# A change to a kernel

A Trainium2 kernel in raw Bass for eight cores. Each change is traced through the code before it is run; then its result is given, and at the end why.

## The inputs

From the reference program:

~~~python
D_MODEL = 4096
BATCH = 4
SEQ = 2048
DEPTH = 1
MIX_WIDTH = D_MODEL
HEAD_DIM = 128
CONV_WIDTH = MIX_WIDTH // 2
GMLP_WIDTH = MIX_WIDTH - CONV_WIDTH
CONV_GROUPS = CONV_WIDTH // HEAD_DIM
GMLP_HEADS = GMLP_WIDTH // HEAD_DIM
CONV_K = 3
CHUNK = 128
D_FF = 4 * D_MODEL
IN_PROJ_WIDTH = 3 * CONV_WIDTH + 2 * GMLP_WIDTH
EPS = 1e-5
kernel_name = "hybrid_shortconv_gmlp_block"
def setup_inputs(seed: int = 0) -> dict:
    key = jax.random.key(seed)
    ks = jax.random.split(key, 13)
    f32 = jnp.float32
    x = jax.random.normal(ks[0], (BATCH, SEQ, D_MODEL), f32)
    mix_norm_g = 1.0 + 0.02 * jax.random.normal(ks[1], (DEPTH, D_MODEL), f32)
    w_in = jax.random.normal(ks[2], (DEPTH, D_MODEL, IN_PROJ_WIDTH), f32) * D_MODEL ** -0.5
    conv_w = jax.random.normal(ks[3], (DEPTH, CONV_K, CONV_WIDTH), f32) * CONV_K ** -0.5
    spatial_w = jax.random.normal(ks[4], (DEPTH, GMLP_HEADS, CHUNK, CHUNK), f32) * (0.5 * CHUNK ** -0.5)
    spatial_b = 1.0 + 0.02 * jax.random.normal(ks[5], (DEPTH, GMLP_HEADS, CHUNK), f32)
    conv_out_norm_g = 1.0 + 0.02 * jax.random.normal(ks[6], (DEPTH, CONV_WIDTH), f32)
    gmlp_out_norm_g = 1.0 + 0.02 * jax.random.normal(ks[7], (DEPTH, GMLP_WIDTH), f32)
    w_out = jax.random.normal(ks[8], (DEPTH, MIX_WIDTH, D_MODEL), f32) * MIX_WIDTH ** -0.5
    mlp_norm_g = 1.0 + 0.02 * jax.random.normal(ks[9], (DEPTH, D_MODEL), f32)
    w_up = jax.random.normal(ks[10], (DEPTH, D_MODEL, D_FF), f32) * D_MODEL ** -0.5
    w_down = jax.random.normal(ks[11], (DEPTH, D_FF, D_MODEL), f32) * D_FF ** -0.5
    final_norm_g = 1.0 + 0.02 * jax.random.normal(ks[12], (D_MODEL,), f32)
    return {"x": x, "mix_norm_g": mix_norm_g, "w_in": w_in, "conv_w": conv_w,
            "spatial_w": spatial_w, "spatial_b": spatial_b,
            "conv_out_norm_g": conv_out_norm_g, "gmlp_out_norm_g": gmlp_out_norm_g,
            "w_out": w_out, "mlp_norm_g": mlp_norm_g, "w_up": w_up, "w_down": w_down,
            "final_norm_g": final_norm_g}
~~~

## The kernel

This version passes the check below. Parts that the changes do not touch are left out, as marked.

~~~python
import numpy as np
from contextlib import ExitStack
import concourse.bass as bass
import concourse.mybir as mybir
from concourse.bass_utils import run_bass_kernel_spmd
F32 = mybir.dt.float32
BF16 = mybir.dt.bfloat16
AF = mybir.ActivationFunctionType
ALU = mybir.AluOpType
AXX = mybir.AxisListType.X
D = 4096
TOK = 1024
NT = 8
KC = 32
CW = 2048
DFF = 16384
EPS = 1e-5
NP = DFF // 256
KN = 6
NK = 10
NPP = NP - KN * NK
NPL = 2 * NPP
NPAR = 112
NWARM = 44
XTW = TOK + 2
NQ = 2 * NK
LASTQ = 2 * NQ - 1
KBX = [(0, 4), (4, 8), (8, 16), (16, 24), (24, 32)]
XS = [(0, 4), (4, 8), (8, 12), (12, 14)]
UP_FIRST = (5, 2, 6, 1, 3, 4, 7)
UP_ORDER = (1, 6, 7, 5, 2, 3, 4)
OPS = (3, 5, 4, 2, 1, 6, 7)
ORDER = (0, 1, 4, 5, 2, 3, 6, 7)
class Steps:
    def __init__(self, nc, es, known):
        self.nc, self.es, self.known = nc, es, known
        self.sems, self.count, self.seen = {}, {}, {}
    def sem(self, name):
        if name not in self.sems:
            self.sems[name] = self.es.enter_context(self.nc.semaphore(name))
            self.count[name] = 0
        return self.sems[name]
    def one(self, name, *key, by=1):
        s = self.sem(name)
        self.count[name] += by
        assert (name, key) not in self.seen, (name, key)
        self.seen[name, key] = self.count[name]
        return s, by
    def dma(self, name, *key):
        return self.one(name, *key, by=16)
    def at(self, name, *key):
        s = self.sem(name)
        return s, self.known[name, key] if self.known else 1
# ... lines 54 to 60 left out
    def spatial(hd):
        return [(("s", hd, h), ("dve_in", "bias", hd, h)) for h in range(2)]
# ... lines 63 to 91 left out
        for half in (1, 0):
# ... lines 93 to 106 left out
        for half in range(2):
# ... lines 108 to 111 left out
GROUPS = psum_groups()
BANK = {k: i % 8 for i, (k, _) in enumerate(GROUPS)}
BANK_FREE = {GROUPS[i][0]: GROUPS[i - 8][1] for i in range(8, len(GROUPS))}
def build(known):
    nc = bass.Bass("TRN2", target_bir_lowering=False)
    dt_in = lambda n, s: nc.dram_tensor(n, s, F32, kind="ExternalInput").ap()
# ... lines 118 to 130 left out
    w_d = dt_in("w_d", [NK * 16, 128, KN * 512])
    w_pl = dt_in("w_pl", [8, 128, NPL * 512])
    out = nc.dram_tensor("out", [TOK, D], F32, kind="ExternalOutput").ap()
    h_d = nc.dram_tensor("h_d", [8, 128, 4096], F32).ap()
    hh_d = nc.dram_tensor("hh_d", [4, 128, 4096], F32).ap()
    a7_d = [[nc.dram_tensor("a7_d%d_%d" % (k, h), [128, 7 * KN * 256], BF16).ap() for h in range(2)]
            for k in range(NK)]
    m_d = [[nc.dram_tensor("m_d%d_%d" % (i, j), [128, 2048], F32).ap() for j in range(4)] for i in range(2)]
    al_d = nc.dram_tensor("al_d", [NPL, 128, TOK], BF16).ap()
    with ExitStack() as es:
        sb = lambda n, s, d: es.enter_context(nc.sbuf_tensor(n, s, d))
        st = Steps(nc, es, known)
        one, dma, at = st.one, st.dma, st.at
        AB_BYTES = 65536 + KC * XTW * 2
        T_BYTES = 46 * 1024
        AB = sb("AB", [128, AB_BYTES // 4], F32)
        TT = sb("TT", [128, T_BYTES // 4], F32)
        WS = sb("ws", [128, 8192], F32)
# ... lines 149 to 152 left out
        ps = [es.enter_context(nc.psum_tensor("ps%d" % i, [128, 512], F32)) for i in range(8)]
        def view(t, lo, n, dt=F32):
            ap = t[:, lo // 4:(lo + n * (4 if dt == F32 else 2) + 3) // 4]
            return ap if dt == F32 else ap.bitcast(dt)[:, 0:n]
        slots = [view(WS, i * 8192, 4096, BF16) for i in range(4)] + \
                [view(TT, 16384 + i * 8192, 4096, BF16) for i in range(2)]
        yT = view(AB, 0, 32768, BF16).rearrange("p (c t) -> p c t", t=TOK)
        XT = view(AB, 65536, KC * XTW, BF16).rearrange("p (c t) -> p c t", t=XTW)
        X2 = view(AB, 65536, 32768, BF16).rearrange("p (c t) -> p c t", t=TOK)
# ... lines 162 to 199 left out
        a21 = view(TT, 13312, 512, BF16)
        ah = [view(t_, lo, 7 * KN * 256, BF16) for t_, lo in ((TT, 11264), (AB, 12288))]
        ah3 = [a.rearrange("p (o i t) -> p o i t", i=KN, t=256) for a in ah]
        AH_CUT = [slice(0, 4 * KN * 256), slice(4 * KN * 256, 7 * KN * 256)]
        W_AT = [[(AB, lo) for lo in (0, 6144, 33792, 39936, 46080, 52224, 58368)],
                [(TT, 32768), (TT, 38912)] + [(WS, 6144 * i) for i in range(5)]]
        wdb = [[view(t_, lo, KN * 512, BF16) for t_, lo in W_AT[s]] for s in range(2)]
        wop = [{3: w[0], 5: w[1], 2: w[2], 4: w[3], 1: w[4], 6: w[5], 7: w[6]} for w in wdb]
        AL_AT = [[(WS, 2048 * i) for i in range(NPL)],
                 [(AB, lo) for lo in (58368, 60416, 62464, 8192, 10240)] + [(TT, 45056), (WS, 30720), (TT, 8192)]]
        al = [[view(t_, lo, TOK, BF16) for t_, lo in p] for p in AL_AT]
        PL_AT = [[(TT, 24576), (TT, 16384), (WS, 16384), (WS, 24576)],
                 [(AB, lo) for lo in (0, 33792, 41984, 50176)]]
        wpl = [[view(t_, lo, NPL * 512, BF16) for t_, lo in p] for p in PL_AT]
        mg = view(TT, 0, 2048)
        mgt = [mg[:, i * 512:(i + 1) * 512] for i in range(4)]
        hs = view(TT, 8192, 512)
        junk2 = view(AB, 64512, 512, BF16)
        gf1 = [view(TT, 45056, 512), view(WS, 30720, 512)]
        hu = [view(TT, 0, 1024), view(TT, 4096, 1024)]
        gf2 = view(TT, 11264, 2048)
        HH_AT = [(TT, 19456), (AB, 12288), (AB, 20480), (WS, 0), (WS, 8192), (WS, 16384), (TT, 32768)]
        hh = [view(t_, lo, 2048).rearrange("p (b c) -> p b c", c=512) for t_, lo in HH_AT]
        g1 = pcol[:, 0:32]
        ga = pcol[:, 32:48]
        gb = pcol[:, 48:64]
# ... lines 226 to 241 left out
        def slot_of(i):
            if i >= UP0:
                p = (i - UP0) // 2
                return (p % 3 if p < NP - 4 else p % 2) * 2 + i % 2
            return i % 4
        half_cols = lambda h: slice(h * 512, (h + 1) * 512)
        pcs = lambda p: slice(p * 342, (p + 1) * 342)
        def blk(Q):
            return Q // 2 if Q < NQ else 2 * NK - 1 - Q // 2
        def at_acc(b, t):
            return acc[:, b, t, :]
        def turn_done(db):
            return [at("turn%d" % t, db) for t in range(NT)]
        def acc_of(dl, m, tp):
            return {3: (2 * dl + 1, tp), 5: (2 * dl + 1, tp), 4: (2 * dl, tp + 4), 2: (2 * dl, tp + 4),
                    1: (2 * dl + 1, tp + 4), 6: (2 * dl + 1, tp + 4), 7: (2 * dl, tp)}[m]
        def mend_tiles(j):
            g, odd = j // 2, j % 2
            dl, tp = g // 4, g % 4
            return dl, tp, [(0, tp + 4, 1), (1, tp + 4, 3)] if odd else [(1, tp, 2), (0, tp, 0)]
        FQ = [(b, t0) for dl in range(2) for half in range(2) for t0 in (2 * half, 2 * half + 4)
              for b in (2 * dl, 2 * dl + 1)]
        def sync_program(e):
            for k in range(4):
                e.dma_start(out=xst[k], in_=xT[k]).then_inc(*dma("x%d" % k, k))
                e.dma_start(out=fst[1][:, half_cols(k)], in_=w_kq[0][:, half_cols(k)]).then_inc(*dma("w0a%d" % k))
            e.dma_start(out=fst[0], in_=w_kq[0][:, 2048:4096]).then_inc(*dma("w0b"))
            for k in (4, 5):
                e.dma_start(out=xst[k], in_=xT[k]).then_inc(*dma("x%d" % k, k))
            def bias_load(hd):
                e.dma_start(out=biasb[hd % 2], in_=sp_b[hd].partition_broadcast(128)).then_inc(
                    *dma("bias%d" % (hd % 2), hd))
# ... lines 274 to 279 left out
            def x_load(db):
                e.dma_start(out=xr[db % 2], in_=x[:, db * 512:(db + 1) * 512].rearrange(
                    "(t p) c -> p t c", p=128)).then_inc(*dma("xr%d" % (db % 2), db))
                e.dma_start(out=g2b[db % 2], in_=g2r[db * 512:(db + 1) * 512].partition_broadcast(128)).then_inc(
                    *dma("g2b%d" % (db % 2), db))
            def turn(db, t):
                e.wait_ge(*at("dve_out", "x2", db, t))
                e.dma_start_transpose(out=X2[:, db * 4:db * 4 + 4, t * 128:(t + 1) * 128], in_=x2t[t]).then_inc(
                    *dma("turn%d" % t, db))
# ... lines 289 to 292 left out
            for db in range(8):
# ... lines 294 to 300 left out
                e.wait_ge(*at("dve_out", "o", db, 0, 7))
                e.dma_start(out=h_d[db].rearrange("p (t c) -> p t c", c=512), in_=xr[db % 2]).then_inc(
                    *dma("h_store%d" % (db % 2), db))
            def store_plain(p):
                quad = {11: A7[1], 22: A7[2], 12: A7[5], 21: A7[6]} if p % 2 else \
                    {11: A7[3], 22: A7[4], 12: a12, 21: a21}
                e.wait_ge(*at("act_up", "q11", p))
                for i, (n, c, h) in enumerate(((11, 0, 0), (21, 0, 1), (12, 1, 0), (22, 1, 1))):
                    if p > 0:
                        e.wait_ge(*at("al_st%d" % i, p - 1))
                    e.dma_start(out=al_d[2 * p + c][:, half_cols(h)], in_=quad[n]).then_inc(*dma("al_st%d" % i, p))
            def store_seven(p):
                k, i = divmod(p - NPP, KN)
                e.wait_ge(*at("dve_up", "a7", p, 7))
                for h in range(2):
                    src = at7_last if p == NP - 1 else at7
                    e.dma_start(out=a7_d[k][h].rearrange("p (o i t) -> p o i t", i=KN, t=256)[:, :, i, :],
                                in_=src[:, :, h * 256:(h + 1) * 256]).then_inc(
                        *dma("a7_last%d" % h if p == NP - 1 else "a7_st%d" % h, p))
            def half_load(h, k, n):
                for c in range(2):
                    if n > 0:
                        e.wait_ge(*at("pe_dn", "m", n, h, (2, 7)[c], 1))
                    e.dma_start(out=ah[h][:, AH_CUT[c]], in_=a7_d[k][h][:, AH_CUT[c]]).then_inc(
                        *dma("ah%d" % (2 * h + c), n))
            for p in range(NP):
                if p == NP - 2:
# ... lines 328 to 330 left out
                    e.dma_start(out=view(WS, 0, NPL * 1024, BF16).rearrange("p (c t) -> p c t", t=TOK),
                                in_=al_d.rearrange("c p t -> p c t")).then_inc(*dma("al", 0))
                if p < NPP:
                    store_plain(p)
# ... lines 335 to 340 left out
            store_seven(NP - 1)
            e.wait_ge(*at("pe_dn", "p22", 0, 3))
            half_load(0, 0, 0)
            for h in range(2):
                e.wait_ge(*at("a7_last%d" % h, NP - 1))
            def hh_load(i):
                t = ORDER[i]
                e.dma_start(out=hh[i % 7], in_=hh_d[:, :, t * 512:(t + 1) * 512].rearrange("b p c -> p b c")).then_inc(
                    *dma("hh%d" % (i % 7), i))
            for Q in range(1, LASTQ - 1, 2):
                if Q != NQ - 1:
                    for h in range(2):
                        half_load(h, blk(Q + 1), Q)
            e.wait_ge(*at("pe_dn", "m", LASTQ - 1, 1, 7, 1))
            e.wait_ge(*at("dve_dn", "mend_g", 15, 1))
            for c in range(NPL):
                e.dma_start(out=al[1][c], in_=al_d[c]).then_inc(*dma("al", 1 + c))
            e.wait_ge(*at("pe_dn", "m", LASTQ, 0, 7, 1))
            e.dma_start(out=gf2, in_=fin_g[2048:4096].partition_broadcast(128)).then_inc(*dma("gf2"))
            for i in range(2):
                e.wait_ge(*at("hh_st%d" % i, 15))
            hh_load(0)
            e.wait_ge(*at("pe_dn", "m", LASTQ, 1, 7, 1))
            for i in range(1, 7):
                hh_load(i)
            def store(t, c0, src):
                w = src.shape[1] * src.shape[2]
                first = (t, c0) == (ORDER[0], 0)
                e.dma_start(out=out[t * 128:(t + 1) * 128, c0:c0 + w].rearrange("p (b c) -> p b c", c=512),
                            in_=src).then_inc(*dma("out_first" if first else "out", t, c0))
# ... lines 371 to 391 left out
        def pool_program(e):
            def w_load(i):
                e.dma_start(out=slots[slot_of(i)], in_=order[i]).then_inc(*dma("slot%d" % slot_of(i), i))
            def first_x(k):
                if k >= 8:
                    e.wait_ge(*at("act_in", "x_sq", k - 8))
                e.dma_start(out=xst[k % 8], in_=xT[k]).then_inc(*dma("xp%d" % (k % 8), k))
            def first_half(i):
                e.dma_start(out=slots[1][:, i * 2048:(i + 1) * 2048], in_=w_kq[1][:, i * 2048:(i + 1) * 2048]).then_inc(
                    *dma("w1%s" % "vu"[i]))
# ... lines 402 to 443 left out
            def pair_load(p):
                for f in range(2):
                    i = UP0 + 2 * p + f
                    old = p - 3 if p < NP - 2 else p - 2
                    if old == 0:
                        e.wait_ge(*at("pe_up", "up", 0, 7))
                    elif old > 0:
                        e.wait_ge(*at("pe_up", "up", old, (3, 4)[f]))
                    w_load(i)
            e.wait_ge(*at("h_store1", 7))
            e.wait_ge(*at("act_out", "sq", 7, 7))
            e.wait_ge(*at("dve_out", "x2", 7, 7))
            for p in range(2, NP - 2):
                pair_load(p)
            def plain_load(n, b):
                e.dma_start(out=wpl[n][b], in_=w_pl[4 * n + b]).then_inc(*dma("wpl%d" % b, n))
            e.wait_ge(*at("pe_up", "up", NP - 5, 4))
            plain_load(0, 1)
            plain_load(0, 0)
            pair_load(NP - 2)
            pair_load(NP - 1)
            def wd_load(Q):
                n, k, dl = Q // NQ, blk(Q), Q % 2
                for j in (0, 2, 1, 3):
                    if Q >= 2:
                        e.wait_ge(*at("pe_dn", "m", Q - 2, 1, (3, 5, 2, 4)[j], 1))
                    elif Q == 1 and j >= 2:
                        e.wait_ge(*at("pe_dn", "p22", 1, 3))
                    e.dma_start(out=wdb[Q % 2][j], in_=w_d[k * 16 + (2 * n + dl) * 4 + j]).then_inc(
                        *dma("wd%d_%d" % (Q % 2, j), Q))
            e.wait_ge(*at("pe_up", "up", NP - 1, 6))
            wd_load(0)
            e.wait_ge(*at("pe_up", "up", NP - 1, 4))
            plain_load(0, 3)
            plain_load(0, 2)
            def untangle(dl, half):
                for tp in (2 * half, 2 * half + 1):
                    e.wait_ge(*at("dve_dn", "acc", LASTQ - 1 + dl, half, 7, tp % 2))
                    t12, t21, t11, t22 = at_acc(2 * dl + 1, tp), at_acc(2 * dl, tp + 4), at_acc(2 * dl, tp), \
                        at_acc(2 * dl + 1, tp + 4)
                    e.tensor_tensor(out=t11, in0=t11, in1=t12, op=ALU.subtract).then_inc(*one("pool_dn", 11, dl, tp))
                    e.tensor_tensor(out=t21, in0=t21, in1=t12, op=ALU.subtract).then_inc(*one("pool_dn", 21, dl, tp))
                    e.wait_ge(*at("pool_dn", 21, dl, tp))
                    e.tensor_tensor(out=t22, in0=t22, in1=t21, op=ALU.subtract).then_inc(*one("pool_dn", 22, dl, tp))
            for Q in range(LASTQ):
                if Q % 2 == 0 and Q not in (0, NQ):
                    e.wait_ge(*at("ah1", Q - 1))
                wd_load(Q + 1)
            untangle(0, 0)
            e.wait_ge(*at("pe_dn", "m", LASTQ - 1, 1, 7, 1))
            for b in range(4):
                plain_load(1, b)
            untangle(0, 1)
            untangle(1, 0)
            untangle(1, 1)
            e.wait_ge(*at("gf2"))
            for t in ORDER:
                e.wait_ge(*at("act_dn", "last", t, 1))
# ... lines 502 to 504 left out
        def act_program(e):
# ... lines 506 to 518 left out
            def root(dst, src, width, bias, *key):
                e.activation(out=dst, in_=src, func=AF.Sqrt, scale=1.0 / width, bias=bias).then_inc(*one(*key))
            def u_gelu(hd, p):
                g = gu[hd % 4][:, half_cols(p)]
                e.wait_ge(*at("dve_in", "u", hd, p))
                e.activation(out=g, in_=g, func=AF.Gelu_apprx_tanh).then_inc(*one("act_in", "u", hd, p))
            def v_gelu(n, t, src):
                e.activation(out=gv[:, t, :], in_=src, func=AF.Gelu_apprx_tanh, scale=inv8[:, t:t + 1]).then_inc(
                    *one("act_in", "v", n, t))
            def spatial(hd):
                for h in range(2):
                    e.wait_ge(*at("dve_in", "gate", hd, h))
                    if hd > 0:
                        e.wait_ge(*at("dve_in", "ysq", hd - 1, h))
                    e.activation(out=sq[h], in_=tb[h], func=AF.Square).then_inc(*one("act_in", "ysq", hd, h))
                    e.activation(out=yT[:, 16 + hd, half_cols(h)], in_=tb[h], func=AF.Copy,
                                 scale=gb[:, hd:hd + 1]).then_inc(*one("act_in", "y", hd, h))
# ... lines 536 to 584 left out
            def copy(src, dst, *key):
                e.activation(out=dst, in_=src, func=AF.Copy).then_inc(*one("act_up", *key))
            def relu(src, dst, *key):
                e.activation(out=dst, in_=src, func=AF.Relu).then_inc(*one("act_up", *key))
            def square(src, dst, *key):
                e.activation(out=dst, in_=src, func=AF.Square).then_inc(*one("act_up", *key))
            def quads(p):
                if p < NPP and p % 2:
                    return {11: A7[1], 22: A7[2], 12: A7[5], 21: A7[6]}
                a = A7_LAST if p == NP - 1 else A7
                return {11: a[3], 22: a[4], 12: a12, 21: a21}
# ... lines 596 to 607 left out
            for p in range(1, NP):
                A, B, C = [ps[BANK[n, p]][:] for n in "ABC"]
# ... lines 610 to 645 left out
            def spill(dl, half):
                for tp in (2 * half, 2 * half + 1):
                    e.wait_ge(*at("dve_dn", "acc", NQ - 2 + dl, half, 7, tp % 2))
                    e.dma_start(out=m_d[dl][tp].rearrange("p (b t c) -> p b t c", b=2, c=512),
                                in_=acc[:, 2 * dl:2 * dl + 2, tp:tp + 5:4, :]).then_inc(*dma("md%d" % (4 * dl + tp)))
            def hs_load(j, n):
                dl, tp, tiles = mend_tiles(j)
                b, t = 2 * dl + tiles[n][0], tiles[n][1]
                if n or j:
                    e.wait_ge(*at("dve_dn", "mend_h", *((j, 0) if n else (j - 1, 1))))
                e.dma_start(out=hs, in_=h_d[b][:, t * 512:(t + 1) * 512]).then_inc(*dma("hs", j, n))
            def mend_load(j):
                dl, tp, tiles = mend_tiles(j)
                if j % 8 == 0:
                    for b in (2 * dl, 2 * dl + 1):
                        if j:
                            e.wait_ge(*at("dve_dn", "mend_g", j - 1, 1))
                        e.dma_start(out=gf1[b % 2], in_=fin_g[b * 512:(b + 1) * 512].partition_broadcast(128)).then_inc(
                            *dma("gf1_%d" % (b % 2), j))
                if j % 2 == 0:
                    for n in range(2):
                        if j > 0:
                            e.wait_ge(*at("hh_st%d" % n, j - 1))
                    e.wait_ge(*at("md%d" % (4 * dl + tp)))
                    e.dma_start(out=mg, in_=m_d[dl][tp]).then_inc(*dma("mg", j))
                hs_load(j, 0)
            def mend(j):
                dl, tp, tiles = mend_tiles(j)
                for n, (bo, t, i) in enumerate(tiles):
# ... lines 675 to 680 left out
                    if n == 0:
                        hs_load(j, 1)
                    e.wait_ge(*at("dve_dn", "mend_g", j, n))
                    e.dma_start(out=hh_d[b][:, t * 512:(t + 1) * 512], in_=mgt[i]).then_inc(*dma("hh_st%d" % n, j))
            def h_load(i):
                b, t0 = FQ[i]
                if i >= 2:
                    e.wait_ge(*at("dve_dn", "fold", i - 2, 1))
                e.dma_start(out=hu[i % 2], in_=h_d[4 + b][:, t0 * 512:(t0 + 2) * 512]).then_inc(*dma("hu%d" % (i % 2), i))
            for Q in (NQ - 2, NQ - 1):
                spill(Q % 2, 0)
                spill(Q % 2, 1)
            mend_load(0)
            for j in range(16):
                mend(j)
                if j < 15:
                    mend_load(j + 1)
            for n in range(2):
                e.wait_ge(*at("hh_st%d" % n, 15))
            for i in range(10):
                h_load(i)
            def finish(t):
                i = ORDER.index(t)
                e.wait_ge(*at("dve_dn", "inv", t))
                e.wait_ge(*at("hh%d" % (i % 7), i))
                e.activation(out=hh[i % 7], in_=hh[i % 7], func=AF.Copy, scale=fin8[:, t:t + 1]).then_inc(
                    *one("act_dn", "x", t))
                e.wait_ge(*at("pool_dn", "g", t))
                v = acc[:, 0:2, t, :]
                e.activation(out=v, in_=v, func=AF.Copy, scale=fin8[:, t:t + 1]).then_inc(*one("act_dn", "low", t))
            junk_free = ("act_dn", "mend", 15, 1)
            for i, (t, b) in enumerate([(t, b) for t in ORDER for b in range(4)]):
                if i in (0, 1, 4, 5, 8, 9):
                    h_load(10 + 2 * (i // 4) + i % 4)
                e.wait_ge(*at("dve_dn", "last", t, b))
                e.wait_ge(*at(*junk_free))
                junk_free = ("act_dn", "last", t, b)
                e.activation(out=junk2, in_=at_acc(b, t), func=AF.Square,
                             accum_out=statp[:, t * 8 + 4 + b:t * 8 + 5 + b]).then_inc(*one("act_dn", "last", t, b))
                u = ORDER[i // 4 - 1]
                if b == 1 and i > 4:
                    e.wait_ge(*at("dve_dn", "sum", u))
                    root(fin8[:, u:u + 1], fin8[:, u:u + 1], D, EPS, "act_dn", "root", u)
                if b == 2 and i > 4:
                    finish(u)
            t = NT - 1
# ... lines 727 to 736 left out
        def dve_program(e):
            def add(dst, a, b, key, op=ALU.add):
                e.tensor_tensor(out=dst, in0=a, in1=b, op=op).then_inc(*one(*key))
# ... lines 740 to 776 left out
            def u_scale(hd, p, src):
                e.tensor_tensor(out=gu[hd % 4][:, half_cols(p)], in0=src, in1=inv_bc[:, 2 + p * 512:514 + p * 512],
                                op=ALU.mult).then_inc(*one("dve_in", "u", hd, p))
            def u_piece(hd, p):
                e.wait_ge(*at("pe_in", "u", hd, p))
                if p == 0:
                    e.wait_ge(*at("dve_in", "gate", hd - 4, 1))
                u_scale(hd, p, ps[BANK["u", hd, p]][:])
# ... lines 785 to 862 left out
            def x2_scale(db, t):
                if db > 0:
                    e.wait_ge(*at("turn%d" % t, db - 1))
                e.scalar_tensor_tensor(out=x2t[t], in0=xr[db % 2][:, t, :], scalar=guard[:, t:t + 1], in1=g2b[db % 2],
                                       op0=ALU.mult, op1=ALU.mult).then_inc(*one("dve_out", "x2", db, t))
            def x_sum(n, i0, i1):
                r = slice(i0, i1)
                o, a, b, op = {1: (S1, x11, x22, ALU.add), 6: (S6, x11, x12, ALU.add), 7: (S7, x21, x22, ALU.add),
                               3: (x12, x12, x22, ALU.subtract), 4: (x21, x21, x11, ALU.subtract)}[n]
                e.tensor_tensor(out=o[:, r], in0=a[:, r], in1=b[:, r], op=op).then_inc(*one("dve_up", "x", n, i0))
            def w_sum(p, n):
                f0, f1 = [slots[slot_of(UP0 + 2 * p + f)] for f in range(2)]
                b11, b12, b21, b22 = f0[:, 0:2048], f0[:, 2048:4096], f1[:, 0:2048], f1[:, 2048:4096]
                s1, s2, s5 = wsum[p % 2]
                o, a, b, op = {5: (s5, b11, b12, ALU.add), 2: (s2, b21, b22, ALU.add), 1: (s1, b11, b22, ALU.add),
                               6: (b21, b21, b11, ALU.subtract), 7: (b12, b12, b22, ALU.subtract)}[n]
                e.tensor_tensor(out=o, in0=a, in1=b, op=op).then_inc(*one("dve_up", "w", p, n))
            def w_here(p):
                for i in (UP0 + 2 * p, UP0 + 2 * p + 1):
                    e.wait_ge(*at("slot%d" % slot_of(i), i))
            LAST_X = [((6, 0), (6, 1)), ((6, 2), (6, 3)), ((7, 0), (7, 1)), ((7, 2),), (), (), (), ()]
# ... lines 884 to 953 left out
            def mlp_scale():
                e.reduce_sum(out=tmp8, in_=statp[:].rearrange("p (t b) -> p t b", b=8), axis=AXX).then_inc(
                    *one("dve_up", "scale", 0))
                e.wait_ge(*at("dve_up", "scale", 0))
                e.tensor_scalar(out=tmp8, in0=tmp8, scalar1=1.0 / D, scalar2=EPS, op0=ALU.mult, op1=ALU.add).then_inc(
                    *one("dve_up", "scale", 1))
                for i in range(2):
                    e.wait_ge(*at("dve_up", "scale", 1 + i))
                    add(tmp8, tmp8, guard, ("dve_up", "scale", 2 + i), ALU.mult)
                e.wait_ge(*at("dve_up", "scale", 3))
                e.reciprocal(out=inv2m, in_=tmp8).then_inc(*one("dve_up", "inv2m"))
            M = {n: ps[BANK["up", 0, n]][:] for n in UP_FIRST}
# ... lines 966 to 1004 left out
            def next_sum(p, n):
                if p + 1 < NP:
                    if n == 1:
                        w_here(p + 1)
                    if n in (1, 2, 5):
                        e.wait_ge(*at("pe_up", "up", p - 1, n))
                    w_sum(p + 1, n)
            for p in range(1, NP):
                A, B, C, E = [ps[BANK[n, p]][:] for n in "ABCE"]
# ... lines 1014 to 1039 left out
            def wd_sum(Q, n):
                o = wop[Q % 2]
                r, a, b, op = {6: (6, 2, 3, ALU.add), 3: (3, 3, 5, ALU.subtract), 1: (1, 2, 5, ALU.add),
                               7: (7, 4, 5, ALU.add), 4: (4, 4, 2, ALU.subtract)}[n]
                if n == 6:
                    for j in range(4):
                        e.wait_ge(*at("wd%d_%d" % (Q % 2, j), Q))
                    if Q >= 2:
                        e.wait_ge(*at("pe_dn", "m", Q - 2, 1, 7, 1))
                add(o[r], o[a], o[b], ("dve_dn", "w", Q, n), op)
            def evict(dst, src, *key):
                e.tensor_copy(out=dst, in_=src).then_inc(*one(*key))
            for dl in range(2):
                for tp in range(4):
                    pa, pb = ps[BANK["pa", dl, tp]][:], ps[BANK["pb", dl, tp]][:]
                    t12 = at_acc(2 * dl + 1, tp)
                    e.wait_ge(*at("pe_dn", "p12", dl, tp))
                    evict(t12, pa, "dve_dn", "p12", dl, tp)
                    e.wait_ge(*at("pe_dn", "p21", dl, tp))
                    e.wait_ge(*at("dve_dn", "p12", dl, tp))
                    add(at_acc(2 * dl, tp + 4), pb, t12, ("dve_dn", "p21", dl, tp))
                    e.wait_ge(*at("pe_dn", "p11", dl, tp))
                    evict(at_acc(2 * dl, tp), pa, "dve_dn", "p11", dl, tp)
                    e.wait_ge(*at("pe_dn", "p22", dl, tp))
                    evict(at_acc(2 * dl + 1, tp + 4), pb, "dve_dn", "p22", dl, tp)
                    if (dl, tp) == (0, 0):
                        sevens(NP - 1)
                    if dl == 1:
                        for m in ((6,), (3,), (1, 7), (4,))[tp]:
                            wd_sum(0, m)
            def h_add(v, t, c, *key):
                e.scalar_tensor_tensor(out=v, in0=v, scalar=inv2m[:, t:t + 1], in1=c, op0=ALU.mult,
                                       op1=ALU.add).then_inc(*one("dve_dn", *key))
            def mend_step(j, r):
                dl, tp, tiles = mend_tiles(j)
                subs = [(3, 1)] if j % 2 else [(0, 2), (1, 2)]
                if r in (1, 2) and r <= len(subs):
                    a, b = subs[r - 1]
                    if j % 2 == 0:
                        e.wait_ge(*at("mg", j))
                    add(mgt[a], mgt[a], mgt[b], ("dve_dn", "mend_s", j, r - 1), ALU.subtract)
                if r in (3, 10):
                    n = 0 if r == 3 else 1
                    bo, t, i = tiles[n]
                    e.wait_ge(*at("hs", j, n))
                    e.wait_ge(*at("dve_dn", "mend_s", j, len(subs) - 1))
                    h_add(mgt[i], t, hs, "mend_h", j, n)
                if r in (5, 12):
                    n = 0 if r == 5 else 1
                    bo, t, i = tiles[n]
                    e.wait_ge(*at("act_dn", "mend", j, n))
                    e.wait_ge(*at("gf1_%d" % bo, j // 8 * 8))
                    add(mgt[i], mgt[i], gf1[bo], ("dve_dn", "mend_g", j, n), ALU.mult)
            def fold(i, x):
                b, t0 = FQ[i]
                e.wait_ge(*at("pool_dn", 22, b // 2, t0 % 4 + x))
                if x == 0:
                    e.wait_ge(*at("hu%d" % (i % 2), i))
                h_add(at_acc(b, t0 + x), t0 + x, hu[i % 2][:, x * 512:(x + 1) * 512], "fold", i, x)
            unit = ("dve_dn", "p22", 1, 3)
            for Q in range(2 * NQ):
                dl = Q % 2
                sums = dict(zip((1, 4, 7, 9, 11) if dl else (5, 7, 9, 11, 13), (6, 3, 1, 7, 4)))
                for half in range(2):
                    folds = dict(zip((4, 5, 7, 8, 10, 11, 12, 13), [(4 * half + i, x) for i in range(4) for x in range(2)]))
                    e.wait_ge(*at(*unit))
                    unit = ("dve_dn", "acc", Q, half, 7, 1)
                    for r, (m, x) in enumerate([(m, x) for m in OPS for x in range(2)]):
                        tp = 2 * half + x
                        v = at_acc(*acc_of(dl, m, tp))
                        bank = ps[BANK["w" if m in (5, 2, 6) else "z", Q, half, x]][:]
                        e.wait_ge(*at("pe_dn", "m", Q, half, m, x))
                        if Q // 2 == NK and m == 3:
                            e.wait_ge(*at("md%d" % (4 * dl + tp)))
                        if m in (5, 2, 6):
                            e.wait_ge(*at("dve_dn", "acc", Q, half, {5: 3, 2: 4, 6: 1}[m], x))
                        if Q // 2 == NK and m in (3, 4, 1, 7):
                            evict(v, bank, "dve_dn", "acc", Q, half, m, x)
                        else:
                            add(v, bank, v, ("dve_dn", "acc", Q, half, m, x))
                        if half == 1 and Q < LASTQ and r in sums:
                            wd_sum(Q + 1, sums[r])
                        if half == 0 and 0 <= Q - NQ - 2 < 16:
                            mend_step(Q - NQ - 2, r)
                        if Q == LASTQ and r in folds:
                            fold(*folds[r])
            def inverse(t):
                e.wait_ge(*at("act_dn", "root", t))
                e.reciprocal(out=fin8[:, t:t + 1], in_=fin8[:, t:t + 1]).then_inc(*one("dve_dn", "inv", t))
            def both(t):
                v = acc[:, 2:4, t, :]
                e.wait_ge(*at("dve_dn", "inv", t))
                e.wait_ge(*at("gf2"))
                e.scalar_tensor_tensor(out=v, in0=v, scalar=fin8[:, t:t + 1],
                                       in1=gf2[:, 1024:2048].rearrange("p (b c) -> p b c", c=512), op0=ALU.mult,
                                       op1=ALU.mult).then_inc(*one("dve_dn", "both", t))
            for i, (t, b) in enumerate([(t, b) for t in ORDER for b in range(4)]):
                if i in (0, 1, 4, 5, 8, 9, 12, 13):
                    f = 8 + 2 * (i // 4) + i % 4
                    fold(f, 0)
                    fold(f, 1)
                v = at_acc(b, t)
                e.wait_ge(*at("pe_dn", "last", t, b))
                if b == 0:
                    e.wait_ge(*at("dve_dn", "fold", 7, 1))
                if b >= 2:
                    e.wait_ge(*at("dve_dn", "fold", 8 + i // 8 * 2 + b - 2, 1))
                e.scalar_tensor_tensor(out=v, in0=ps[BANK["last", t, b]][:], scalar=inv2m[:, t:t + 1], in1=v,
                                       op0=ALU.mult, op1=ALU.add).then_inc(*one("dve_dn", "last", t, b))
                if (t, b) == (NT - 1, 3):
                    e.wait_ge(*at("act_dn", "last", t, 2))
                    e.reduce_sum(out=tmp8[:, 0:1], in_=statp[:, t * 8:t * 8 + 7], axis=AXX).then_inc(
                        *one("dve_dn", "rest0"))
# ... lines 1153 to 1155 left out
                u = ORDER[i // 4 - 1]
                if b == 1 and i > 4:
                    e.wait_ge(*at("act_dn", "last", u, 3))
                    e.reduce_sum(out=fin8[:, u:u + 1], in_=statp[:, u * 8:u * 8 + 8], axis=AXX).then_inc(
                        *one("dve_dn", "sum", u))
                if b == 2 and i > 4:
                    inverse(u)
                    both(u)
# ... lines 1164 to 1170 left out
        def pe_program(e):
            def begin(*key):
                if key in BANK_FREE:
                    e.wait_ge(*at(*BANK_FREE[key]))
                return ps[BANK[key]]
# ... lines 1176 to 1179 left out
            def run(bank, pairs, name, *key, first=True, last=True, again=False):
                for i, (l, r) in enumerate(pairs):
                    mm = e.matmul(bank, lhsT=l, rhs=r, start=first and i == 0, stop=last and i == len(pairs) - 1,
                                  skip_group_check=again)
                mm.then_inc(*one(name, *key))
            def slot_here(i):
                e.wait_ge(*at("slot%d" % slot_of(i), i))
                return slots[slot_of(i)]
            for q, (k0, k1) in enumerate(KBX):
# ... lines 1189 to 1212 left out
                for i in range(8):
                    hd, p = i // 2, i % 2
                    run(begin("u0", q, i)[:], [(sl[:, off + k * 512 + hd * 128:off + k * 512 + hd * 128 + 128],
                                                XT[:, k0 + k, 2 + p * 512:514 + p * 512]) for k in range(n)],
                        "pe_in", "u0", q, i)
            def in_piece(slot, lo, n, name, *key):
                run(begin(*key)[:, 0:n], [(slot[:, kc * 128:(kc + 1) * 128], XT[:, kc, lo:lo + n]) for kc in range(KC)],
                    name, *key)
            def sums(bank, *key):
                for t in range(NT):
                    mm = e.matmul(bank[:, t:t + 1], lhsT=sqacc[:, t * 128:(t + 1) * 128], rhs=ones_f[:, 0:1],
                                  start=True, stop=True)
                mm.then_inc(*one(*key))
            def spatial(hd):
                for h in range(2):
                    bank = begin("s", hd, h)
                    if hd == 0:
                        e.wait_ge(*at("pool_in"))
                    if h == 0:
                        e.wait_ge(*at("act_in", "v", hd // 4, 7))
                    for ck in range(4):
                        c = h * 4 + ck
                        mm = e.matmul(bank[:, ck * 128:ck * 128 + 128], lhsT=gv[:, c, hd % 4 * 128:hd % 4 * 128 + 128],
                                      rhs=wm3[:, hd, :], start=True, stop=True)
                    mm.then_inc(*one("pe_in", "s", hd, h))
# ... lines 1238 to 1290 left out
            def w_of(p, n):
                f0, f1 = [slots[slot_of(UP0 + 2 * p + f)] for f in range(2)]
                return {1: wsum[p % 2][0], 2: wsum[p % 2][1], 5: wsum[p % 2][2], 3: f0[:, 0:2048], 7: f0[:, 2048:4096],
                        6: f1[:, 0:2048], 4: f1[:, 2048:4096]}[n]
            def product(p, n, bank, i0=0, i1=16, first=True, last=True, again=False):
                w = w_of(p, n)
                for i in range(i0, i1):
                    mm = e.matmul(bank[:], lhsT=w[:, i * 128:(i + 1) * 128], rhs=xop[n][:, i], start=first and i == i0,
                                  stop=last and i == i1 - 1, skip_group_check=again)
                return mm
# ... lines 1301 to 1319 left out
            for p in range(1, NP):
                A, B, C, E = [ps[BANK[n, p]] for n in "ABCE"]
# ... lines 1322 to 1336 left out
            def plain(n, b, t, bank, first, *key):
                w = wpl[n][b]
                run(bank[:], [(a[:, t * 128:(t + 1) * 128], w[:, c * 512:(c + 1) * 512]) for c, a in enumerate(al[n])],
                    "pe_dn", *key, first=first, again=not first)
            e.wait_ge(*at("al", 0))
            for dl in range(2):
                for b in (2 * dl + 1, 2 * dl):
                    e.wait_ge(*at("wpl%d" % b, 0))
                for tp in range(4):
                    pa, pb = begin("pa", dl, tp), ps[BANK["pb", dl, tp]]
# ... lines 1347 to 1353 left out
            def loaded(Q):
                k = Q // 2
                if k == 0:
                    return 0
                return NQ - 3 if k == NK else 2 * k - 1
            for Q in range(2 * NQ):
                for half in range(2):
                    for m in OPS:
# ... lines 1362 to 1367 left out
                        for x in range(2):
# ... lines 1369 to 1371 left out
                                bank = ps[BANK[kind, Q, half, x]]
                                e.wait_ge(*at("dve_dn", "acc", Q, half, {4: 3, 2: 5, 1: 4, 6: 2, 7: 1}[m], x))
                            w = wop[Q % 2][m]
                            run(bank[:], [(ah3[half][:, OPS.index(m), i, x * 128:(x + 1) * 128],
                                           w[:, i * 512:(i + 1) * 512]) for i in range(KN)],
                                "pe_dn", "m", Q, half, m, x, first=m in (3, 5, 6), again=m not in (3, 5, 6))
            e.wait_ge(*at("al", NPL))
            for b in range(4):
                e.wait_ge(*at("wpl%d" % b, 1))
            for t in ORDER:
                for b in range(4):
                    plain(1, b, t, begin("last", t, b), True, "last", t, b)
        with nc.Block() as block:
            block.sync(sync_program)
            block.gpsimd(pool_program)
# ... lines 1387 to 1390 left out
def build_nc():
    return build(build(None)[1])[0]
# ... lines 1393 to 1447 left out
~~~

## The check

Each version is built for the chip and then run in the instruction-level simulator with its race detector on. The run must end, and the outputs must be finite and agree with the reference within bounds. A version can fail by a data race, a semaphore race, a deadlock, NaN or inf, wrong values, a read of memory that it has not written, or a refusal by the build. The simulator fills memory that was never written with NaN and refuses most reads of bytes that still belong to an earlier tile.

## Change 1, to the kernel above

~~~diff
--- before.py
+++ after.py
@@ -137,6 +137,7 @@
             for k in range(NK)]
     m_d = [[nc.dram_tensor("m_d%d_%d" % (i, j), [128, 2048], F32).ap() for j in range(4)] for i in range(2)]
     al_d = nc.dram_tensor("al_d", [NPL, 128, TOK], BF16).ap()
+    wpl_d = nc.dram_tensor("wpl_d", [8, 128, NPL * 512], BF16).ap()
     with ExitStack() as es:
         sb = lambda n, s, d: es.enter_context(nc.sbuf_tensor(n, s, d))
         st = Steps(nc, es, known)
@@ -216,7 +217,7 @@
         hs = view(TT, 8192, 512)
         junk2 = view(AB, 64512, 512, BF16)
         gf1 = [view(TT, 45056, 512), view(WS, 30720, 512)]
-        hu = [view(TT, 0, 1024), view(TT, 4096, 1024)]
+        hu = [view(t_, lo, 1024) for t_, lo in ((TT, 0), (TT, 4096), (TT, 27648), (AB, 28672), (WS, 24576), (TT, 40960))]
         gf2 = view(TT, 11264, 2048)
         HH_AT = [(TT, 19456), (AB, 12288), (AB, 20480), (WS, 0), (WS, 8192), (WS, 16384), (TT, 32768)]
         hh = [view(t_, lo, 2048).rearrange("p (b c) -> p b c", c=512) for t_, lo in HH_AT]
@@ -261,6 +262,9 @@
             return dl, tp, [(0, tp + 4, 1), (1, tp + 4, 3)] if odd else [(1, tp, 2), (0, tp, 0)]
         FQ = [(b, t0) for dl in range(2) for half in range(2) for t0 in (2 * half, 2 * half + 4)
               for b in (2 * dl, 2 * dl + 1)]
+        H_SEQ = (0, 1, 2, 3, 8, 4, 5, 9, 10, 11, 12, 13, 6, 7, 14, 15)
+        H_BUF = dict(zip(H_SEQ, (0, 1, 0, 1, 2, 0, 1, 5, 3, 4, 2, 0, 1, 5, 3, 4)))
+        H_OLD = {2: 0, 3: 1, 4: 2, 5: 3, 12: 8, 13: 4, 6: 5, 7: 9, 14: 10, 15: 11}
         def sync_program(e):
             for k in range(4):
                 e.dma_start(out=xst[k], in_=xT[k]).then_inc(*dma("x%d" % k, k))
@@ -351,10 +355,27 @@
                 if Q != NQ - 1:
                     for h in range(2):
                         half_load(h, blk(Q + 1), Q)
+            def al_load(c):
+                e.dma_start(out=al[1][c], in_=al_d[c]).then_inc(*dma("al", 1 + c))
+            def plain_load(b):
+                e.dma_start(out=wpl[1][b], in_=wpl_d[4 + b]).then_inc(*dma("wpm%d" % b))
+            e.wait_ge(*at("dve_dn", "mend_g", 15, 1))
+            e.wait_ge(*at("plc", 7))
+            for c in (5, 6, 7):
+                al_load(c)
+            e.wait_ge(*at("pe_dn", "m", LASTQ - 1, 1, 5, 1))
+            plain_load(0)
+            al_load(3)
+            al_load(4)
+            e.wait_ge(*at("pe_dn", "m", LASTQ - 1, 1, 2, 1))
+            plain_load(1)
+            e.wait_ge(*at("pe_dn", "m", LASTQ - 1, 1, 1, 1))
+            plain_load(2)
+            e.wait_ge(*at("pe_dn", "m", LASTQ - 1, 1, 6, 1))
+            plain_load(3)
             e.wait_ge(*at("pe_dn", "m", LASTQ - 1, 1, 7, 1))
-            e.wait_ge(*at("dve_dn", "mend_g", 15, 1))
-            for c in range(NPL):
-                e.dma_start(out=al[1][c], in_=al_d[c]).then_inc(*dma("al", 1 + c))
+            for c in (0, 1, 2):
+                al_load(c)
             e.wait_ge(*at("pe_dn", "m", LASTQ, 0, 7, 1))
             e.dma_start(out=gf2, in_=fin_g[2048:4096].partition_broadcast(128)).then_inc(*dma("gf2"))
             for i in range(2):
@@ -455,11 +476,15 @@
             e.wait_ge(*at("dve_out", "x2", 7, 7))
             for p in range(2, NP - 2):
                 pair_load(p)
-            def plain_load(n, b):
-                e.dma_start(out=wpl[n][b], in_=w_pl[4 * n + b]).then_inc(*dma("wpl%d" % b, n))
+                if p % 4 == 0 and p // 4 in range(3, 11):
+                    i = p // 4 - 3
+                    e.dma_start(out=wpl_d[i], in_=w_pl[i]).then_inc(*dma("plc", i))
+            def plain_load(b):
+                e.dma_start(out=wpl[0][b], in_=wpl_d[b]).then_inc(*dma("wpl%d" % b, 0))
+            e.wait_ge(*at("plc", 7))
             e.wait_ge(*at("pe_up", "up", NP - 5, 4))
-            plain_load(0, 1)
-            plain_load(0, 0)
+            plain_load(1)
+            plain_load(0)
             pair_load(NP - 2)
             pair_load(NP - 1)
             def wd_load(Q):
@@ -474,8 +499,8 @@
             e.wait_ge(*at("pe_up", "up", NP - 1, 6))
             wd_load(0)
             e.wait_ge(*at("pe_up", "up", NP - 1, 4))
-            plain_load(0, 3)
-            plain_load(0, 2)
+            plain_load(3)
+            plain_load(2)
             def untangle(dl, half):
                 for tp in (2 * half, 2 * half + 1):
                     e.wait_ge(*at("dve_dn", "acc", LASTQ - 1 + dl, half, 7, tp % 2))
@@ -490,9 +515,6 @@
                     e.wait_ge(*at("ah1", Q - 1))
                 wd_load(Q + 1)
             untangle(0, 0)
-            e.wait_ge(*at("pe_dn", "m", LASTQ - 1, 1, 7, 1))
-            for b in range(4):
-                plain_load(1, b)
             untangle(0, 1)
             untangle(1, 0)
             untangle(1, 1)
@@ -684,9 +706,10 @@
                     e.dma_start(out=hh_d[b][:, t * 512:(t + 1) * 512], in_=mgt[i]).then_inc(*dma("hh_st%d" % n, j))
             def h_load(i):
                 b, t0 = FQ[i]
-                if i >= 2:
-                    e.wait_ge(*at("dve_dn", "fold", i - 2, 1))
-                e.dma_start(out=hu[i % 2], in_=h_d[4 + b][:, t0 * 512:(t0 + 2) * 512]).then_inc(*dma("hu%d" % (i % 2), i))
+                if i in H_OLD:
+                    e.wait_ge(*at("dve_dn", "fold", H_OLD[i], 1))
+                e.dma_start(out=hu[H_BUF[i]], in_=h_d[4 + b][:, t0 * 512:(t0 + 2) * 512]).then_inc(
+                    *dma("hu%d" % H_BUF[i], i))
             for Q in (NQ - 2, NQ - 1):
                 spill(Q % 2, 0)
                 spill(Q % 2, 1)
@@ -697,7 +720,15 @@
                     mend_load(j + 1)
             for n in range(2):
                 e.wait_ge(*at("hh_st%d" % n, 15))
-            for i in range(10):
+            for i in H_SEQ[:4]:
+                h_load(i)
+            e.wait_ge(*at("pe_dn", "m", LASTQ, 0, 7, 1))
+            for i in H_SEQ[4:7]:
+                h_load(i)
+            e.wait_ge(*at("pe_dn", "m", LASTQ, 1, 5, 1))
+            h_load(9)
+            e.wait_ge(*at("pe_dn", "m", LASTQ, 1, 7, 1))
+            for i in (10, 11, 12):
                 h_load(i)
             def finish(t):
                 i = ORDER.index(t)
@@ -710,8 +741,8 @@
                 e.activation(out=v, in_=v, func=AF.Copy, scale=fin8[:, t:t + 1]).then_inc(*one("act_dn", "low", t))
             junk_free = ("act_dn", "mend", 15, 1)
             for i, (t, b) in enumerate([(t, b) for t in ORDER for b in range(4)]):
-                if i in (0, 1, 4, 5, 8, 9):
-                    h_load(10 + 2 * (i // 4) + i % 4)
+                for f in {4: (7,), 8: (13, 6), 12: (14, 15)}.get(i, ()):
+                    h_load(f)
                 e.wait_ge(*at("dve_dn", "last", t, b))
                 e.wait_ge(*at(*junk_free))
                 junk_free = ("act_dn", "last", t, b)
@@ -1094,14 +1125,15 @@
                 b, t0 = FQ[i]
                 e.wait_ge(*at("pool_dn", 22, b // 2, t0 % 4 + x))
                 if x == 0:
-                    e.wait_ge(*at("hu%d" % (i % 2), i))
-                h_add(at_acc(b, t0 + x), t0 + x, hu[i % 2][:, x * 512:(x + 1) * 512], "fold", i, x)
+                    e.wait_ge(*at("hu%d" % H_BUF[i], i))
+                h_add(at_acc(b, t0 + x), t0 + x, hu[H_BUF[i]][:, x * 512:(x + 1) * 512], "fold", i, x)
             unit = ("dve_dn", "p22", 1, 3)
             for Q in range(2 * NQ):
                 dl = Q % 2
                 sums = dict(zip((1, 4, 7, 9, 11) if dl else (5, 7, 9, 11, 13), (6, 3, 1, 7, 4)))
                 for half in range(2):
-                    folds = dict(zip((4, 5, 7, 8, 10, 11, 12, 13), [(4 * half + i, x) for i in range(4) for x in range(2)]))
+                    folds = {11: (8, 0), 12: (8, 1), 2: (2, 0), 3: (2, 1), 6: (3, 0), 7: (3, 1)} if half else \
+                        {3: (0, 0), 4: (0, 1), 6: (1, 0), 7: (1, 1)}
                     e.wait_ge(*at(*unit))
                     unit = ("dve_dn", "acc", Q, half, 7, 1)
                     for r, (m, x) in enumerate([(m, x) for m in OPS for x in range(2)]):
@@ -1123,6 +1155,8 @@
                             mend_step(Q - NQ - 2, r)
                         if Q == LASTQ and r in folds:
                             fold(*folds[r])
+            LAST_FOLDS = {3: (9,), 6: (4,), 7: (5,), 10: (10,), 11: (11,), 14: (12,), 16: (13,), 20: (6,), 22: (7,),
+                          24: (14,), 26: (15,)}
             def inverse(t):
                 e.wait_ge(*at("act_dn", "root", t))
                 e.reciprocal(out=fin8[:, t:t + 1], in_=fin8[:, t:t + 1]).then_inc(*one("dve_dn", "inv", t))
@@ -1134,16 +1168,12 @@
                                        in1=gf2[:, 1024:2048].rearrange("p (b c) -> p b c", c=512), op0=ALU.mult,
                                        op1=ALU.mult).then_inc(*one("dve_dn", "both", t))
             for i, (t, b) in enumerate([(t, b) for t in ORDER for b in range(4)]):
-                if i in (0, 1, 4, 5, 8, 9, 12, 13):
-                    f = 8 + 2 * (i // 4) + i % 4
+                for f in LAST_FOLDS.get(i, ()):
                     fold(f, 0)
                     fold(f, 1)
                 v = at_acc(b, t)
                 e.wait_ge(*at("pe_dn", "last", t, b))
-                if b == 0:
-                    e.wait_ge(*at("dve_dn", "fold", 7, 1))
-                if b >= 2:
-                    e.wait_ge(*at("dve_dn", "fold", 8 + i // 8 * 2 + b - 2, 1))
+                e.wait_ge(*at("dve_dn", "fold", FQ.index((b, t // 2 * 2)), 1))
                 e.scalar_tensor_tensor(out=v, in0=ps[BANK["last", t, b]][:], scalar=inv2m[:, t:t + 1], in1=v,
                                        op0=ALU.mult, op1=ALU.add).then_inc(*one("dve_dn", "last", t, b))
                 if (t, b) == (NT - 1, 3):
@@ -1377,7 +1407,7 @@
                                 "pe_dn", "m", Q, half, m, x, first=m in (3, 5, 6), again=m not in (3, 5, 6))
             e.wait_ge(*at("al", NPL))
             for b in range(4):
-                e.wait_ge(*at("wpl%d" % b, 1))
+                e.wait_ge(*at("wpm%d" % b))
             for t in ORDER:
                 for b in range(4):
                     plain(1, b, t, begin("last", t, b), True, "last", t, b)
~~~

### Trace

**1. Hunks, in order.**
- `wpl_d`: new BF16 DRAM scratch, [8, 128, 4096].
- `hu`: two buffers become six (TT 0, TT 4096, TT 27648, AB 28672, WS 24576, TT 40960).
- `H_SEQ`, `H_BUF`, `H_OLD`: load order, buffer and previous tenant of each h load.
- sync: the `al[1]` loads go in order 5,6,7,3,4,0,1,2 with staged waits, and `wpl[1]` loads arrive from `wpl_d` on new semaphores `wpm0..3`.
- pool: casts `w_pl` into `wpl_d` on `plc`; `wpl[0]` comes from `wpl_d`; the old `plain_load(1, b)` block is removed.
- act: `h_load` uses the new tables and stages.
- dve: `fold` uses `H_BUF`; new `folds`, `LAST_FOLDS` and fold wait.
- pe: waits on `wpm` instead of `wpl`; `at("al", NPL)` is unchanged.

**2. `wpl_d`.** NP = 16384/256 = 64, so NPP = 64 - 60 = 4 and NPL = 8. The loop tests `p % 4 == 0 and p // 4 in range(3, 11)`: p = 12 writes block 0, p = 24 block 3, p = 40 block 7. All eight are written. F32 to BF16 is a cast, which the Trainium skill's DMA page allows only from GpSimd, and this queue is GpSimd. Both readers wait for `at("plc", 7)`, which is 8 × 16 = 128, the full total. That wait admits no partial set of completions, so the DRAM reads are ordered.

**3. `wpl[1]` over `wdb[0]`.** LASTQ = 39, so LASTQ-1 = 38 uses `wdb[0]`. Each destination is 8192 bytes.
- b=0 is AB 0..8192, over w[0] and w[1], operands 3 and 5. The wait is for product 5 of half 1, and OPS runs 3,5,4,2,1,6,7.
- b=1 is 33792..41984, over w[2] and w[3], operands 2 and 4; the wait is for product 2.
- b=2 is 41984..50176, over w[3] and w[4], operands 4 and 1; the wait is for product 1.
- b=3 is 50176..58368, over w[4] and w[5], operands 1 and 6; the wait is for product 6.

Matmuls complete in program order, so each wait also covers half 0. Each `wpm` has one load and one full-value wait. No fault in these bytes.

**4. `al[1]` destinations.** c = 5, 6, 7 are TT 45056, WS 30720 and TT 8192: `gf1[0]`, `gf1[1]` and `hs`. The wait `mend_g, 15, 1` is the last read of gf1 and follows the last hs read. c = 3, 4 are AB 8192..12288, inside w[1] (operand 5), after product 5. c = 0, 1, 2 are AB 58368..64512, which is w[6] (operand 7), after product 7. The overwrites are ordered against earlier readers.

**5. Does the PE wait still cover all eight `al` loads?** The counter is advanced by `one` in code order: `self.count[name] += by; self.seen[name, key] = self.count[name]`. Before the change, c = 0..7 gave key 1 = 32 through key 8 = 144, and key 8 was last. Now:
- key 0 (first `al` load): 16
- c=5, key 6: 32
- c=6, key 7: 48
- c=7, key 8: 64
- c=3, key 4: 80; c=4, key 5: 96
- c=0, key 1: 112; c=1, key 2: 128; c=2, key 3: 144

PE runs `e.wait_ge(*at("al", NPL))`, with NPL = 8, hence key 8. `at` returns `self.known[name, key]`, so the wait is now `al >= 64` rather than 144.

**6. Could another wait supply the missing order?** PE next waits for `wpm0..3`. Those are other DMAs, and c = 0, 1, 2 are issued after the load of `wpm3`. PE's `begin("last", ...)` waits only for a bank's previous reader. DVE's and Pool's printed waits name none of the `al` loads. The gf2, hh and h loads have their own semaphores. Nothing printed carries the completion of c = 0, 1, 2 to PE before its first `al[1]` reads.

**7. What can meet `al >= 64`?** After the first 16, 48 more are needed. Sync issues c = 3, 4 after product 5 without waiting for `al`, so five or more loads can be in flight on this one semaphore. Increments of c = 3, 4, 0, 1, 2 can fill the count in place of c = 5, 6, 7. The skill's DMA page warns of exactly this when in-flight DMAs share a semaphore. The later increments are also unordered with the wait. `plain(1, ...)` then reads all of `al[1]`, so an unordered read of AB 58368 follows as a data race. In ordinary timing product set 39 gives the loads time to land, so wrong numbers are less likely than a detector report.

**8. `hu` memory.**
- Buffer 2 is TT 27648..31744, inside ah[0] (11264..32768), clear of hh0, which ends at 27648. Load 8 waits for product 7 of Q 39 half 0.
- Buffer 3 is AB 28672..32768, inside ah[1], past the hh tile ending at 28672; load 10 waits for half 1's product 7.
- Buffer 4 is WS 24576..28672, inside `wdb[1]` w[6], operand 7, after the same wait.
- Buffer 5 is TT 40960..45056, inside w[1], operand 5; load 9 waits for product 5 of half 1.

The new buffers are clean.

**9. Fold order and deadlock.** Reuse pairs match `H_OLD`: 0→2→4→13 and 1→3→5→6 on buffers 0 and 1, 8→12 on 2, 10→14 on 3, 11→15 on 4, 9→7 on 5. Folds in Q 39 are 0,1, then 2,3,8; fold 8 needs `untangle(1, 0)`, which waits for half 0 of Q 39, already done. In the last loop t=0 needs 0,1,8,9 (9 at i=3); t=4 needs 2,3,10,11 (by i=11); t=2 needs 4,5,12,13 (13 at i=16); t=6 needs 6,7,14,15 (15 at i=26). ACT issues 7 at i=4 after fold 9, 13 and 6 at i=8 after folds 4 and 5 (DVE i=6, 7), and 14, 15 at i=12 after folds 10, 11. No cycle appears.

**10. Forecast.** The pool, PSUM and conv lines left out do not bear on the `al` count. The one fault is `at("al", NPL)`, now an intermediate value of 64 out of 144 that different increments can meet and that later increments are not ordered with. The wait executes before the matmuls that would expose the data race, so a semaphore race is the expected first report, with the unordered `al[1]` reads as the close alternative.

Verdict before the run: it fails with a semaphore race (chance of passing: 4 in 100).

### Result

The version failed with a semaphore race.

~~~text
SemaphoreRace: PE (I-27293) waits for semaphore $141 al >= 64, which can be met by SP (I-642) (incremented it to 32), SP (I-643) (incremented it to 48), SP (I-644) (incremented it to 64) and also by SP (I-656) (incremented it to 112), SP (I-657) (incremented it to 128), SP (I-658) (incremented it to 144): on hardware the wait may pass after either.
~~~

## Trying a fix

Steps 5 to 7 found this fault. The message's `al >= 64` is key 8; 32, 48, 64 are c = 5, 6, 7 (I-642 to I-644), and 112, 128, 144 are c = 0, 1, 2 (I-656 to I-658). PE must wait for key 3, the total 144.

~~~diff
--- before.py
+++ after.py
@@ -1406,5 +1406,5 @@
                                            w[:, i * 512:(i + 1) * 512]) for i in range(KN)],
                                 "pe_dn", "m", Q, half, m, x, first=m in (3, 5, 6), again=m not in (3, 5, 6))
-            e.wait_ge(*at("al", NPL))
+            e.wait_ge(*at("al", 3))
             for b in range(4):
                 e.wait_ge(*at("wpm%d" % b))
~~~

Key 3 belongs to c = 2, the last `al` load issued, so the wait asks for 144, which all nine loads together are needed to reach, and every `al[1]` tile is then ordered before PE reads it. The sync queue issues those loads after products that precede this wait, so no cycle arises. The `hu`, `plc` and `wpm` waits follow their own issue order. The remaining risk is a second fault in lines left out. Chance of passing: 90 in 100.

The patched version passed the check.

The run confirms that the wait for 144 ends the race and that no second fault shows; the patched version was not run on a chip. The patch cures the fault, since all nine `al` loads must land before PE reads `al[1]`. It gives up no overlap that was sound and keeps the whole change. The literal 3 holds only while c = 2 is issued last, so a new load order would need this line mended again.

## Why change 1 failed

The deciding rule is in `Steps.one`: a key stands for the running total in the order in which the code issues the increments, and `at` returns that total. Before the change `for c in range(NPL)` issued c = 7 last, so key 8 was the full total and protected the `al[1]` reads.

A run on a chip could go wrong too (not tried). Even 64 reached by c = 5, 6, 7 alone leaves c = 0, 1, 2 unawaited, and the Trainium skill's DMA page says that two DMAs in flight on one semaphore can fill each other's count, measured with stale data.

The trace in hindsight. The forecast of the trace was right: it named a semaphore race as the first report. Step 5 decided it, and step 6 holds for c = 0, 1, 2: neither `wpm` nor any other printed wait stands in for them.

The message confirms steps 5 to 7 for c = 0, 1, 2. It does not list the loads at 80 and 96 (c = 3, 4), which step 7 also named.

Step 7's second fault, the unordered reads of `al[1]`, was not reported; in the patched version the wait for 144 orders them. In the simulator that version's pass also agrees with steps 2, 8 and 9, which found no fault in `wpl_d`, the `hu` buffers or the fold order. Step 10's statement about the left-out lines cannot be checked in the print, but the counts agree with it.

To carry over. When DMA loads that share one counting semaphore are reordered, recompute which key is issued last, and check that every wait meant to cover them all names that key's total rather than the highest index.
